# A change to a kernel

A Trainium2 kernel in Tile. Each change is traced through the code before it is run; then its result is given, and at the end why.

## The inputs

From the reference program:

~~~python
D_MODEL = 1024
BATCH = 1
SEQ = 256
DEPTH = 2
GRID_W = 64
CTX_LEN = 256
RMS_EPS = 1e-6
ROPE_BASE = 10000.0
FNET_GROUPS = 4
FNET_GROUP_DIM = 64
FNET_WIDTH = FNET_GROUPS * FNET_GROUP_DIM
NA_HEADS = 12
NA_HEAD_DIM = 64
NA_WIDTH = NA_HEADS * NA_HEAD_DIM
NA_KH = 8
NA_KW = 16
NA_KEYW = 2 * NA_KW
NA_NCB = GRID_W // NA_KW
AB_IN = FNET_WIDTH + 3 * NA_WIDTH
AB_OUT = FNET_WIDTH + NA_WIDTH
RET_HEADS = 4
RET_DK = D_MODEL // RET_HEADS
RET_DV = 2 * RET_DK
RET_QK = RET_HEADS * RET_DK
RET_V = RET_HEADS * RET_DV
RET_IN = 2 * RET_QK + 2 * RET_V
RET_CHUNK = 128
N_EXPERTS = 16
N_GROUPS = 4
EXPERTS_PER_GROUP = N_EXPERTS // N_GROUPS
TOP_K = 2
D_EXPERT = D_MODEL // 2
kernel_name = 'hybrid_fnet_natten_retnet_moe_dit'
_drawn_inputs = setup_inputs
def setup_inputs(seed: int = 0) -> dict:
    key = jax.random.key(seed)
    ks = jax.random.split(key, 20)
    n_even = (DEPTH + 1) // 2
    n_odd = DEPTH // 2
    def nrm(k, shape, scale):
        return jax.random.normal(k, shape, jnp.float32) * scale
    base_decay = -(5.0 + jnp.arange(RET_HEADS, dtype=jnp.float32)) * math.log(2.0)
    return {
        'x': nrm(ks[0], (BATCH, SEQ, D_MODEL), 1.0),
        'c': nrm(ks[1], (BATCH, D_MODEL), 1.0),
        'ctx': nrm(ks[2], (BATCH, CTX_LEN, D_MODEL), 1.0),
        'c_ctx': nrm(ks[3], (D_MODEL,), 1.0),
        'ada_w': nrm(ks[4], (DEPTH, D_MODEL, 6 * D_MODEL), 0.5 * D_MODEL ** -0.5),
        'ada_b': nrm(ks[5], (DEPTH, 6 * D_MODEL), 0.02),
        'norm_g': 1.0 + nrm(ks[6], (DEPTH, 2, D_MODEL), 0.02),
        'final_norm_g': 1.0 + nrm(ks[7], (D_MODEL,), 0.02),
        'mixab_w_in': nrm(ks[8], (n_even, D_MODEL, AB_IN), D_MODEL ** -0.5),
        'mixab_w_out': nrm(ks[9], (n_even, AB_OUT, D_MODEL), AB_OUT ** -0.5),
        'na_rpb': nrm(ks[10], (n_even, NA_HEADS, 2 * NA_KH - 1, 2 * NA_KW - 1), 0.1),
        'ret_w_in': nrm(ks[11], (n_odd, D_MODEL, RET_IN), D_MODEL ** -0.5),
        'ret_w_out': nrm(ks[12], (n_odd, RET_V, D_MODEL), RET_V ** -0.5),
        'ret_decay': base_decay[None, None, :] + nrm(ks[13], (n_odd, 2, RET_HEADS), 0.05),
        'router_w': nrm(ks[14], (D_MODEL, N_EXPERTS), D_MODEL ** -0.5),
        'router_b': nrm(ks[15], (N_EXPERTS,), 0.01),
        'moe_w1': nrm(ks[16], (DEPTH, N_EXPERTS, D_MODEL, D_EXPERT), D_MODEL ** -0.5),
        'moe_w3': nrm(ks[17], (DEPTH, N_EXPERTS, D_MODEL, D_EXPERT), D_MODEL ** -0.5),
        'moe_w2': nrm(ks[18], (DEPTH, N_EXPERTS, D_EXPERT, D_MODEL), D_EXPERT ** -0.5),
    }
def setup_inputs(seed=0):
    import zlib
    import numpy as np
    out = dict(_drawn_inputs(seed))
    spreads = {}
    factors = {'final_norm_g': 2.863, 'na_rpb': 8.0}
    for name, (base, spread) in spreads.items():
        noise = np.random.default_rng([zlib.crc32(name.encode()), seed]).standard_normal(out[name].shape)
        drawn = base * np.exp(spread * noise) if base else spread * noise
        out[name] = __import__('jax').numpy.asarray(drawn.astype(out[name].dtype))
    for name, factor in factors.items():
        out[name] = (out[name] * factor).astype(out[name].dtype)
    return out
~~~

## The kernel

This version passes the check below. Parts that the changes do not touch are left out, as marked.

~~~python
from contextlib import ExitStack
import numpy as np
import concourse.bass as bass
import concourse.tile as tile
from concourse import mybir
F32 = mybir.dt.float32
F32R = mybir.dt.float32r
BF = mybir.dt.bfloat16
I32 = mybir.dt.int32
AF = mybir.ActivationFunctionType
ALU = mybir.AluOpType
AX = mybir.AxisListType
PSUM = bass.MemoryType.PSUM
DRAM = bass.MemoryType.DRAM
D = 1024
EPS = 1e-6
NH = 12
NEG = -1.0e30
SH1, SC1, G1, SH2, SC2, G2 = range(6)
C_ID, C_W4, C_PIDX, C_SEL, C_P = 0, 128, 132, 133, 149
# ... lines 21 to 23 left out
C_W = C_CS + 512
def host_constants():
    cst = np.zeros((128, C_W), np.float32)
# ... lines 27 to 64 left out
class Net:
    def __init__(self, ctx, tc, A, out, stop=None, dbg=None):
        self.ctx, self.tc, self.nc, self.A, self.out = ctx, tc, tc.nc, A, out
# ... lines 68 to 73 left out
        self.sm = self.pool(ctx, "sm", 4)
        self.dram = self.pool(ctx, "dram", 1, space=DRAM)
        self.pre = {}
    def pool(self, es, name, bufs, **kw):
        if kw.get("space") != DRAM:
            kw.setdefault("reuse_waits", "tile")
        return es.enter_context(self.tc.tile_pool(name=name, bufs=bufs, **kw))
    def add_slots(self, es, name, n, side=None, late=False):
        p = self.pool(es, f"{name}{self.uid}", n, **({"side": side} if side else {}))
        self.uid += 1
        slots = self.ring[name]
# ... lines 85 to 88 left out
    def add_raw(self, es, n, late=False):
        self.add_slots(es, "raw", n, "right", late)
    def add_hl(self, es, n, side=None):
        self.add_slots(es, "hl", n, side)
    def next_slot(self, name):
        slots = self.ring[name]
# ... lines 95 to 101 left out
        name, idx, k0, kn, c0, cn = key
# ... lines 103 to 127 left out
    def weight(self, key, pool=0):
        if ("s", key) in self.pre:
            return self.pre.pop(("s", key))
        return self.split(self.load(key), pool)
    @staticmethod
    def wk(w, k, cs=slice(None)):
        n = w[0][0].shape[1]
        hi, lo = w[k // n]
        return hi[:, k % n, cs], lo[:, k % n, cs]
    def rsqrt(self, v):
        nc = self.nc
        n = v.shape[1]
        t = self.sm.tile([128, n], I32, tag="rs_t", name="rs_t")
        y = self.sm.tile([128, n], I32, tag="rs_y", name="rs_y")
        a = self.sm.tile([128, n], F32, tag="rs_a", name="rs_a")
        nc.vector.tensor_scalar(t, v.bitcast(I32), 1, None, ALU.logical_shift_right)
        nc.vector.tensor_scalar(y, t, -1.0, 1597463007.0, ALU.mult, ALU.add)
        yf = y.bitcast(F32)
        hv = self.sm.tile([128, n], F32, tag="rs_h", name="rs_h")
        nc.vector.tensor_scalar(hv, v, -0.5, None, ALU.mult)
        for _ in range(3):
            if n == 1:
                nc.vector.scalar_tensor_tensor(a, yf, hv, yf, ALU.mult, ALU.mult)
            else:
                nc.vector.tensor_tensor(a, yf, yf, ALU.mult)
                nc.vector.tensor_tensor(a, a, hv, ALU.mult)
            nc.vector.scalar_tensor_tensor(yf, a, 1.5, yf, ALU.add, ALU.mult)
        return yf
# ... lines 156 to 158 left out
        ss = self.sm.tile([128, n], F32, tag=f"rms_ss{n}", name="rms_ss")
# ... lines 160 to 163 left out
    def prologue(self):
        nc, A = self.nc, self.A
        c = self.const.tile([128, C_P], F32, name="cst")
        es = ExitStack()
# ... lines 168 to 171 left out
        self.cst = c
        self.ident = c[:, C_ID:C_ID + 128]
# ... lines 174 to 178 left out
        with self.tc.tile_pool(name="prop", bufs=1, space=PSUM, reuse_waits="tile") as p:
# ... lines 180 to 186 left out
        self.rb = self.const.tile([128, 16], F32, name="rb")
        nc.gpsimd.dma_start(self.rb, A["router_b"].partition_broadcast(128))
        nc.gpsimd.tensor_scalar(self.rb, self.rb, 0.5, None, ALU.add)
        self.sc = self.const.tile([128, 4, 4, 4], F32, name="sc")
        self.cb = self.const.tile([128, 3, 128], BF, name="cb")
# ... lines 192 to 198 left out
        nc, A = self.nc, self.A
        vec, ch = c // 2, c % 2
        scale = vec in (SC1, SC2)
# ... lines 202 to 206 left out
        ps = aps[0].tile([128, 512], F32, tag=aps[1], name="ada_ps")
# ... lines 208 to 223 left out
                tp = psp.tile([128, 512], F32, tag="tp", name="ada_tp")
# ... lines 225 to 234 left out
    def ada_step(self, aps, psp, n=1):
        for _ in range(n):
            if self.ada_q:
                self.ada_chunk(*self.ada_q.pop(0), aps, psp)
    def mod_bc(self, pool, layer, vec, i, tag="bc", bufs=None):
        t = pool.tile([128, D], F32, tag=tag, name=tag, bufs=bufs)
        self.nc.gpsimd.dma_start(t, self.modrow[layer, vec][i:i + 1].partition_broadcast(128))
        return t
    def mm3(self, out, lhs, rhs, first, last):
        (lh, ll), (rh, rl) = lhs, rhs
        mm = self.nc.tensor.matmul
        mm(out, lh, rh, start=first, stop=False)
        mm(out, lh, rl, start=False, stop=False)
        self.mm_last = mm(out, ll, rh, start=False, stop=last)
    def norm_scale(self, t, x):
        nc = self.nc
        ss = self.sm.tile([128, 2], F32, tag="r_ss", name="nss")
# ... lines 252 to 263 left out
        tk = slice(128 * (t % 2), 128 * (t % 2) + 128)
        for b0 in (0, 4):
            tp = psp.tile([128, 512], F32, tag="tp", name="nT")
# ... lines 267 to 282 left out
        nc, A, tc = self.nc, self.A, self.tc
# ... lines 284 to 305 left out
                            tp = psp.tile([128, 512], F32, tag="tp", name="nT")
# ... lines 307 to 357 left out
                    at = wa.tile([128, 4, 256], F32, name="at")
# ... lines 359 to 457 left out
                        tmp = wc.tile([128, 512], F32, tag="tmp", name="tmp", bufs=2)
# ... lines 459 to 521 left out
                tp = psp.tile([128, 512], F32, tag="tp", name="pT")
# ... lines 523 to 539 left out
    def decay_setup(self):
        nc, A = self.nc, self.A
        self.dmat = [self.dram.tile([128, 1024], F32, name=f"dmat{i}") for i in range(4)]
        with self.tc.tile_pool(name="dec", bufs=1, reuse_waits="tile", side="right") as s:
# ... lines 544 to 588 left out
    def transpose_split(self, src, blocks, hi, lo, psp, n=128):
        nc = self.nc
        for b0 in range(0, blocks, 4):
            tp = psp.tile([128, 512], F32, tag="tp", name="tsp")
            w = min(4, blocks - b0)
            for b in range(w):
                nc.tensor.transpose(tp[:, 128 * b:128 * b + 128], src[:, 128 * (b0 + b):128 * (b0 + b) + 128],
                                    self.ident)
            tv = tp.rearrange("p (b q) -> p b q", q=128)[:, 0:w]
            nc.scalar.activation(hi[:, b0:b0 + w], tv, AF.Copy)
# ... lines 599 to 604 stand in the diff
            hps = self.pool(es, f"moe_h{layer}", 2, space=PSUM)
            aps = self.pool(es, f"moe_a{layer}", 1, space=PSUM)
            fin = [self.ada_mm(1, c, (hps, "h"), psp) for c in self.fill]
            R = self.route(layer, NT, rp, psp)
            with self.tc.issue_after(R["dve"].ins):
# ... lines 610 to 652 stand in the diff
        self.xc = [xr.tile([128, 8, 256], F32R, name=f"r_xc{i}") for i in range(2)]
        self.kc = [xr.tile([128, 2, 256], F32R, name=f"r_kc{i}") for i in range(2)]
        self.v0 = xr.tile([128, 512], F32, name="r_v0")
        self.ret_wv = wv = [self.weight(("ret_w_in", (), 4 * i, 4, 2048, 512), 2) for i in range(2)]
        self.ret_w0 = w0 = self.weight(self.ret_keys(0)[0], 2)
        self.ada_q = [(1, c) for c in (4, 5, 6, 7, 8, 9)]
        hp = hps, "h"
        after = lambda i: self.tc.issue_after(i.ins)
        x = X["xg"]
        xms = lambda: ep.tile([128, 4, 128], F32, tag="g", name="xm")
        mm, add = self.combine(2, 15)
        last = self.norm_scale(2, x[0])
        with after(last):
            mm, add = self.combine(3, 15)
        last = self.norm_scale(3, x[1])
# ... lines 668 to 679 left out
        self.k_ctx(w0, hps.tile([128, 2, 256], F32, tag="h", name="k_ps"), slice(0, 256))
        self.ada_step(hp, psp)
    def vproj(self, ws, x, t, ps):
        tk = slice(128 * t, 128 * t + 128)
# ... lines 684 to 692 left out
        self.nc.scalar.activation(hi, src, AF.Copy, scale=scale)
# ... lines 694 to 699 left out
    def add_gated(self, t, n, ps, pool, tmp=None):
        nc, h = self.nc, self.h
        ns = slice(512 * n, 512 * n + 512)
# ... lines 703 to 706 left out
    def combine(self, t, e):
        X = self.X
        for n in range(2):
            ns = slice(512 * n, 512 * n + 512)
            acc = X["acc"].get((t, n))
            ps = X["psp"].tile([128, 512], F32, tag="tp", name="f_ps") if acc is None else acc
            e0 = X["done"][t]
            for k in range(e0, e + 1):
                S, yh, yl = X["y"][k]
                st = S[:, 128 * t:128 * t + 128]
                win = t not in X["at"]
                first = k == (e0 if win else 0)
                last = k == (e if win else 15)
                self.nc.tensor.matmul(ps, st, yh[:, ns], start=first, stop=False)
                mm = self.nc.tensor.matmul(ps, st, yl[:, ns], start=False, stop=last)
            if win and e < 15:
                f = self.facc[:, t, ns]
                if e0 == 0:
                    self.nc.vector.tensor_copy(f, ps)
                else:
                    self.nc.vector.tensor_tensor(f, f, ps, ALU.add)
            elif e == 15:
                add = self.add_gated(t, n, ps, X["ep"])
        X["done"][t] = e + 1
        return mm, (add if e == 15 else None)
    def route_setup(self, layer, NT, psp):
        nc = self.nc
        self.xd = self.dram.tile([128 * NT, D], F32, name=f"xd{layer}")
        self.rss, self.rr, self.rq, self.rf, self.xm = {}, {}, [], [], {}
# ... lines 736 to 740 left out
        ps = psp.tile([128, 512], F32, tag="tp", name="rb_ps")
# ... lines 742 to 746 left out
            pb = psp.tile([128, 512], F32, tag="tp", name="rb_bc")
            nc.tensor.matmul(pb[:, 0:16], self.ident[0:2, i:i + 1].to_broadcast([2, 128]), rows, start=True, stop=True)
            nc.vector.tensor_copy(self.rbm[i], pb[:, 0:16])
    def route_half(self, layer, wp, psp, xms=None, flush=False):
# ... lines 751 to 757 left out
    def route_part(self, layer, t, n, wp, psp, xms):
        nc = self.nc
        V = nc.vector
# ... lines 761 to 765 left out
        ns = slice(512 * n, 512 * n + 512)
        x = self.h[:, t, ns]
        xm, B2 = self.xm[t], self.B2
        st = self.st[t % len(self.st)][:, 128 * (t % 4):128 * (t % 4) + 128]
        tp = psp.tile([128, 512], F32, tag="tp", name="rT")
# ... lines 771 to 773 left out
        xT = wp.tile([128, 4, 128], F32, tag="xT2", name="xT2", bufs=2)
        nc.scalar.copy(xT, tp.rearrange("p (b q) -> p b q", q=128))
        ss = self.sm.tile([128, 2], F32, tag=f"rss{t}", name="rss", bufs=1) if n == 0 else self.rss[t]
        self.rss[t] = ss
        jk = wp.tile([128, 512], F32, tag="rjk", name="rjk", bufs=1)
        nc.scalar.activation(jk, x, AF.Square, accum_out=ss[:, n:n + 1])
# ... lines 780 to 784 left out
        def finish():
# ... lines 786 to 790 left out
            sc = self.sc[:, t].rearrange("p g l -> p (g l)")
            sp = wp.tile([128, 128], F32, tag="strips", name="strips", bufs=2)
            V.tensor_copy(sp, st)
            lg = psp.tile([128, 512], F32, tag="tp", name="lg")
            nc.tensor.matmul(lg[:, 0:16], sp, self.cst[:, C_SEL:C_SEL + 16], start=True, stop=True)
            V.scalar_tensor_tensor(sc, lg[:, 0:16], r, self.rbm[t // 2], ALU.mult, ALU.add)
            self.rt_act = nc.scalar.activation(sc, sc, AF.Tanh, scale=0.5)
            nc.scalar.activation(xm, xm, AF.Copy, scale=r)
# ... lines 799 to 804 stand in the diff
        R = {}
        sm = lambda name, shape, dt=F32: rp.tile(shape, dt, name=f"{name}_{layer}")
        sc = self.sc[:, 0:NT]
        G = [128, NT, 4, 4]
# ... lines 809 to 828 stand in the diff
        m2, o2 = first_max(b2, "b")
        V.tensor_tensor(m1, m1, m2, ALU.add)
        _, og = first_max(m1.rearrange("p (t g) -> p t g", g=4), "g")
        ogb = og[:, :, :, None].to_broadcast(G)
        of = sm("of", [128, 2, NT, 16])
# ... lines 834 to 836 left out
        sel = sm("sel", [128, NT + 1, 16], BF)
        V.memset(sel[:, NT], 0.0)
        V.tensor_tensor(sel[:, 0:NT], of[:, 0], of[:, 1], ALU.add)
        rk = psp.tile([128, 512], F32, tag="tp", name="rk")
# ... lines 841 to 845 left out
        rkv = rk[:, :n].rearrange("p (t e) -> p t e", e=16)
        va = sm("va", [128, 2, NT, 32], BF)
        vb = sm("vb", [128, 2, NT, 16], BF)
        for k in range(2):
            for t in range(NT):
# ... lines 851 to 859 stand in the diff
            V.tensor_tensor(t16[:, k], of[:, k], rkv[:, 0:NT], ALU.mult)
        V.tensor_reduce(rank, t16, AX.X, ALU.add)
        R.update(rank=rank, va=va, vb=vb)
        R["tok"] = sm("tok", [128, 16], I32)
        R["gw"] = sm("gw", [128, 16])
        oslot = [sm(f"os{i}", [128, 128], BF) for i in range(2 * NT)]
# ... lines 866 to 868 left out
        rkt = sm("rkt", [128, 1])
        V.tensor_reduce(rkt, rkv[:, NT], AX.X, ALU.max)
        R["ovf"] = sm("ovi", [128, 1], I32)
        V.tensor_scalar(R["ovf"], rkt, 128.0, None, ALU.is_gt)
        def weights():
            w = sm("wk", [128, 2, NT])
            one = sm("one", [128, NT])
            for k in range(2):
                V.tensor_tensor(t16[:, k], of[:, k], sc.rearrange("p t g l -> p t (g l)"), ALU.mult)
            V.tensor_reduce(w, t16, AX.X, ALU.add)
            V.tensor_tensor(one, w[:, 0], w[:, 1], ALU.add)
            V.reciprocal(one, one)
            for k in range(2):
                V.tensor_tensor(w[:, k], w[:, k], one, ALU.mult)
            wb = sm("wb", [128, 3, 2, NT], BF)
            for j in range(3):
                V.tensor_copy(wb[:, j], w)
                if j < 2:
                    V.tensor_tensor(w, w, wb[:, j], ALU.subtract)
            wv = R["wv"] = sm("wv", [128, 2, NT, 3, 16], BF)
            for j in range(3):
                V.tensor_tensor(wv[:, :, :, j], of, wb[:, j, :, :, None].to_broadcast([128, 2, NT, 16]), ALU.mult)
            return self.slot_weights(NT, R, psp, R["gw"], oslot)
# ... lines 892 to 894 left out
    def slots(self, NT, R, p, ps, tok, tk, oslot):
        nc = self.nc
        V = nc.vector
        tb = ps.tile([128, 512], F32, tag="tp", name="tb")
        i = 0
        for k in range(2):
            for t in range(NT):
                rk = R["rank"][:, k, t:t + 1]
                if p:
                    rs = self.sm.tile([128, 1], F32, tag="rshift", name="rshift")
                    V.tensor_scalar(rs, rk, -128.0 * p, None, ALU.add)
                    rk = rs
                V.tensor_scalar(oslot[i], self.cb[:, 2], rk, None, ALU.is_equal)
                nc.tensor.matmul(tb[:, 0:32], oslot[i], R["va"][:, k, t], start=(i == 0), stop=False)
                nc.tensor.matmul(tb[:, 0:16], oslot[i], R["vb"][:, k, t], start=False, stop=(i == 2 * NT - 1))
                i += 1
        V.tensor_copy(tk, tb[:, 16:32])
        V.scalar_tensor_tensor(tk, tk, 4194304.0, tb[:, 0:16], ALU.add, ALU.add)
        return V.tensor_copy(tok, tk)
    def slot_weights(self, NT, R, ps, gw, oslot):
        nc = self.nc
        tb = ps.tile([128, 512], F32, tag="tp", name="tbw")
# ... lines 917 to 923 left out
        nc.vector.tensor_tensor(gw, gw, tb[:, 16:32], ALU.add)
        return nc.vector.tensor_tensor(gw, gw, tb[:, 32:48], ALU.add)
    def gather(self, x, xd, idx, T):
        self.nc.gpsimd.indirect_dma_start(out=x, out_offset=None, in_=xd[:, :],
                                          in_offset=bass.IndirectOffsetOnAxis(ap=idx, axis=0),
# ... lines 929 to 964 stand in the diff
            self.gather(X["xg"][e % len(X["xg"])], self.xd, X["R"]["tok"][:, e:e + 1], X["T"])
    def e_tr(self, e):
        X = self.X
        if e < 16:
            xh, xl = X["xs"][e % 2]
            self.transpose_split(X["xg"][e % len(X["xg"])], 8, xh, xl, X["psp"])
    def e_hid(self, e, nm, half):
        X = self.X
        if e >= 16:
# ... lines 974 to 980 stand in the diff
            self.mm3(X["hs"][e, nm], (xh[:, kk], xl[:, kk]), self.wk(wt, k), kk == 0, kk == 7)
# ... lines 982 to 989 stand in the diff
        gw = R["gw"]
        self.e_hid(e, "moe_w1", 1)
        if 0 < e < 15:
            self.combine_prev(e)
        self.e_hid(e, "moe_w3", 0)
# ... lines 995 to 997 left out
        if e == 15:
            with self.tc.issue_after(self.mm_last.ins):
                self.combine_prev(e)
        g = ep.tile([128, 512], F32, tag="g", name="g")
        nc.scalar.activation(g, hs[e, "moe_w1"], AF.Silu)
        nc.vector.tensor_tensor(g, g, hs[e, "moe_w3"], ALU.mult)
# ... lines 1004 to 1010 stand in the diff
        self.e_hid(e + 1, "moe_w1", 0)
        S = ep.tile([128, T], F32R, tag="S", name="S", bufs=X["keep"])
        self.onehot(S, NT, R["tokf"][:, e:e + 1])
        yh = ep.tile([128, D], F32R, tag="yh", name="yh", bufs=X["keep"])
        yl = ep.tile([128, D], F32R, tag="yl", name="yl", bufs=X["keep"])
        X["y"][e] = S, yh, yl
        for n in range(2):
            ns = slice(512 * n, 512 * n + 512)
            wt = self.weight(("moe_w2", (layer, e), 0, 4, 512 * n, 512))
            ps = psp.tile([128, 512], F32, tag="tp", name="y_ps")
            for k in range(4):
                self.mm3(ps, (gh[:, k], gl[:, k]), self.wk(wt, k), k == 0, k == 3)
            nc.scalar.activation(yh[:, ns], ps, AF.Copy, scale=gw[:, e:e + 1])
            nc.vector.scalar_tensor_tensor(yl[:, ns], ps, gw[:, e:e + 1], yh[:, ns].bitcast(F32),
                                           ALU.mult, ALU.subtract)
    def overflow(self, rv, x, xT):
        nc, A, tc, X = self.nc, self.A, self.tc, self.X
# ... lines 1028 to 1035 stand in the diff
            tok, gw, tokf = small("ftok", I32), small("fgw"), small("ftokf")
            for p in range(1, NT):
                self.slots(NT, R, p, psp, tok, tokf, R["oslot"])
                self.slot_weights(NT, R, psp, gw, R["oslot"])
                for e in range(16):
# ... lines 1041 to 1043 left out
                        tp = psp.tile([128, 512], F32, tag="tp", name="ftp")
# ... lines 1045 to 1047 left out
                        ps = psp.tile([128, 512], F32, tag="tp", name="fh_ps")
# ... lines 1049 to 1056 left out
                        tp = psp.tile([128, 512], F32, tag="tp", name="ftp")
# ... lines 1058 to 1061 left out
                        ps = psp.tile([128, 512], F32, tag="tp", name="fy_ps")
# ... lines 1063 to 1067 left out
                    self.onehot(S, NT, tokf[:, e:e + 1])
                    for t in range(NT):
                        for n in range(2):
                            ps = psp.tile([128, 512], F32, tag="tp", name="ff_ps")
# ... lines 1072 to 1079 stand in the diff
        nc, A, tc = self.nc, self.A, self.tc
        h = self.h
        with ExitStack() as es:
            big = self.pool(es, "r_big", 1)
            psp = self.pool(es, "r_tp", 2, space=PSUM)
            xl = [big.tile([128, 8, 256], F32R, name=f"r_xl{i}") for i in range(2)]
            xs = [xl, self.xc]
            with ExitStack() as es1:
                ogp = self.pool(es1, "r_og", 1)
                og = ogp.tile([128, 2, 2048], F32, name="og")
# ... lines 1090 to 1110 left out
            with ExitStack() as es1:
# ... lines 1112 to 1116 left out
                for n in range(2):
# ... lines 1118 to 1128 left out
                    if n:
                        self.fill = (10, 11)
                        self.prefetch(self.ada_keys(1, self.fill))
                    self.route_half(1, wc, psp, xg[1:])
                    for t in range(2):
                        tmp = wc.tile([128, 512], F32, tag="tmp", name="tmp", bufs=2)
# ... lines 1135 to 1141 stand in the diff
        rope_t = wk.tile([128, 2, 2, 256], F32, name="ropet")
        nc.scalar.dma_start(rope_t, self.A["rope"].rearrange("p (c f q) -> p c f q", c=2, f=2))
        cos, sin = rope_t[:, 0], rope_t[:, 1]
        full, half = slice(0, 256), (slice(0, 64), slice(64, 128))
        def proj(ws, t, name):
            ps = mmp.tile([128, 512], F32, tag="mm", name=name)
            tk = slice(128 * (t % 2), 128 * (t % 2) + 128)
# ... lines 1149 to 1152 left out
        def weights(c0, pool=0):
            return [self.weight(("ret_w_in", (), 4 * i, 4, c0, 512), pool) for i in range(2)]
# ... lines 1155 to 1164 left out
        def vproj(ws, m, ps=None):
# ... lines 1166 to 1170 left out
        for hd in range(4):
# ... lines 1172 to 1222 left out
            for t in range(2):
# ... lines 1224 to 1229 left out
                jk = wk.tile([128, 512], F32, tag="rt", name="jk")
                nc.scalar.activation(jk, ot, AF.Square, accum_out=ss[:, t:t + 1])
            V.tensor_scalar(ss, ss, 1.0 / 512, EPS, ALU.mult, ALU.add)
            r = self.rsqrt(ss)
# ... lines 1234 to 1259 stand in the diff
    def build(self):
        self.prologue()
        self.mixer0()
        self.dump("h0", self.h)
        if self.stop == "h0":
            return
        self.ret_es = ExitStack()
        self.moe(0, 4)
        self.retention()
# ... lines 1269 to 1275 stand in the diff
    a = {k: np.asarray(v) for k, v in inputs.items()}
    for k, s in _SQUEEZE.items():
        a[k] = a[k].reshape(s)
    a["rpb"] = host_rpb(a.pop("na_rpb")[0])
# ... lines 1280 to 1290 left out
    A = {k: nc.dram_tensor("in_" + k, v.shape, mybir.dt.from_np(v.dtype), kind="ExternalInput").ap()
         for k, v in arrays.items()}
# ... lines 1293 to 1297 left out
~~~

## The check

Each version is built for the chip and then run in the instruction-level simulator with its race detector on. The run must end, and the outputs must be finite and agree with the reference within bounds. A version can fail by a data race, a semaphore race, a deadlock, NaN or inf, wrong values, a read of memory that it has not written, or a refusal by the build. The simulator fills memory that was never written with NaN and refuses most reads of bytes that still belong to an earlier tile. Tile gives a tile its slot at its first write; tiles of one tag take their slots in the order in which the code first writes them, while other ready work may be reordered; a deadlock over slots is found when the kernel is built. The race detector takes semaphore waits and drains, with what follows from them, as order. Queue order serves between TensorE's matmuls and transposes, except in the row-tile case below; on another engine it does not order a compute instruction's write after an earlier compute instruction's read, whatever the distance. It also counts as data races, when nothing orders them, two engines on one PSUM bank and 32-partition quadrant, reads included; two matmuls from different row tiles of one tiling mode into one bank and quadrant; and two Pool instructions in which different Q7 cores both read or both write the same 16 partitions, the cores being counted from each operand's start partition. A wait on an engine's compute instruction covers its earlier compute instructions. Most reads of SBUF or PSUM bytes last written under another tensor's name are refused, padding included.

## Change 1, to the kernel above

~~~diff
--- before.py
+++ after.py
@@ -599,6 +599,7 @@
             nc.vector.tensor_tensor(lo[:, b0:b0 + w], tv, hi[:, b0:b0 + w].bitcast(F32), ALU.subtract)
     def moe(self, layer, NT):
         nc = self.nc
+        assert layer == 0
         with ExitStack() as es:
             rp = self.pool(es, f"moe_r{layer}", 1)
             psp = self.pool(es, f"moe_tp{layer}", 2, space=PSUM)
@@ -610,43 +611,29 @@
                 for f in fin:
                     f()
             rv = nc.values_load(R["ovf"][0:1, 0:1], min_val=0, max_val=1)
-            if layer:
-                self.fg = rp.tile([128, D], F32, name="fng")
-                nc.gpsimd.dma_start(self.fg, self.A["final_norm_g"].partition_broadcast(128))
             self.g2 = [self.mod_bc(rp, layer, G2, i, tag=f"g2{i}") for i in range(NT // 2)]
             ep = self.pool(es, f"moe_e{layer}", 2)
             self.xs = [[ep.tile([128, 8, 128], F32R, name=f"{n}{i}", bufs=1) for n in ("xh", "xl")] for i in range(2)]
             self.facc = ep.tile([128, 2, D], F32, name="facc", bufs=1)
             last = R["dve"]
             after = lambda: (es2.enter_context(self.tc.issue_after(i.ins)) for i in (last, self.rt_act))
-            if layer:
-                self.select0(NT, R, ep, psp)
             with ExitStack() as es2:
                 list(after())
                 xg = self.experts_setup(layer, NT, R, ep, psp, hps, aps)
-                if layer:
-                    for e in range(1, len(xg)):
-                        self.e_gather(e)
-                    R["weights"]()
             self.overflow(rv, self.facc[:, 0], self.facc[:, 1])
             with ExitStack() as es2:
                 list(after())
-                if layer == 0:
-                    for e in range(len(xg)):
-                        self.e_gather(e)
-                    self.e_tr(0)
+                for e in range(len(xg)):
+                    self.e_gather(e)
+                self.e_tr(0)
                 self.e_gather(len(xg))
                 self.e_hid(0, "moe_w1", 0)
-                if layer == 0:
-                    R["weights"]()
+                R["weights"]()
                 self.expert(0)
             for e in range(1, 16):
                 self.expert(e)
             self.hx.close()
-            if layer == 0:
-                self.moe0_tail(ep, psp, hps)
-            else:
-                self.final()
+            self.moe0_tail(ep, psp, hps)
     def moe0_tail(self, ep, psp, hps):
         nc, X = self.nc, self.X
         xr = self.pool(self.ret_es, "r_ctx", 1, side="right")
@@ -799,6 +786,21 @@
             nc.gpsimd.tensor_tensor(xm, xm, B2, ALU.add)
             nc.gpsimd.dma_start(self.xd[128 * t:128 * t + 128], xm)
         return finish
+    def first_max(self, sm, v, tag):
+        V = self.nc.vector
+        w4 = self.cst[:, C_W4:C_W4 + 4]
+        if len(v.shape) == 4:
+            v = v.rearrange("p t g l -> p (t g) l")
+        n = v.shape[1]
+        m = sm("m" + tag, [128, n])
+        o = sm("o" + tag, [128, n, 4])
+        f = sm("f" + tag, [128, n])
+        V.tensor_reduce(m, v, AX.X, ALU.max)
+        V.tensor_tensor(o, v, m[:, :, None].to_broadcast([128, n, 4]), ALU.is_equal)
+        V.tensor_tensor(o, o, w4[:, None, :].to_broadcast([128, n, 4]), ALU.mult)
+        V.tensor_reduce(f, o, AX.X, ALU.max)
+        V.tensor_tensor(o, o, f[:, :, None].to_broadcast([128, n, 4]), ALU.is_equal)
+        return m, o
     def route(self, layer, NT, rp, psp):
         nc, cst = self.nc, self.cst
         V = nc.vector
@@ -809,20 +811,7 @@
         bi = sm("bi", G)
         V.scalar_tensor_tensor(bi.rearrange("p t g l -> p t (g l)"), sc.rearrange("p t g l -> p t (g l)"), 0.5,
                                self.rb[:, None, :].to_broadcast([128, NT, 16]), ALU.mult, ALU.add)
-        w4 = cst[:, C_W4:C_W4 + 4]
-        def first_max(v, tag):
-            if len(v.shape) == 4:
-                v = v.rearrange("p t g l -> p (t g) l")
-            n = v.shape[1]
-            m = sm("m" + tag, [128, n])
-            o = sm("o" + tag, [128, n, 4])
-            f = sm("f" + tag, [128, n])
-            V.tensor_reduce(m, v, AX.X, ALU.max)
-            V.tensor_tensor(o, v, m[:, :, None].to_broadcast([128, n, 4]), ALU.is_equal)
-            V.tensor_tensor(o, o, w4[:, None, :].to_broadcast([128, n, 4]), ALU.mult)
-            V.tensor_reduce(f, o, AX.X, ALU.max)
-            V.tensor_tensor(o, o, f[:, :, None].to_broadcast([128, n, 4]), ALU.is_equal)
-            return m, o
+        first_max = lambda v, tag: self.first_max(sm, v, tag)
         m1, o1 = first_max(bi, "a")
         b2 = sm("b2", [128, NT * 4, 4])
         V.scalar_tensor_tensor(b2, o1, -1.0e9, bi.rearrange("p t g l -> p (t g) l"), ALU.mult, ALU.add)
@@ -851,9 +840,6 @@
                 V.tensor_scalar(va[:, k, t, 0:16], of[:, k, t], 128.0 * t, None, ALU.mult)
         V.tensor_scalar(va[:, :, :, 16:32], of, -4194304.0, None, ALU.mult)
         V.tensor_scalar(vb, of, cst[:, C_PIDX:C_PIDX + 1], None, ALU.mult)
-        if layer:
-            R["rs0"] = sm("rs0", [128, NT])
-            V.scalar_tensor_tensor(R["rs0"], rkv[:, 0:NT, 0], 1.0, sel[:, 0:NT, 0], ALU.add, ALU.mult)
         t16 = sm("t16", [128, 2, NT, 16])
         rank = sm("rank", [128, 2, NT])
         for k in range(2):
@@ -929,36 +915,19 @@
                                           bounds_check=T - 1, oob_is_err=False)
     def experts_setup(self, layer, NT, R, ep, psp, hps, aps):
         nc = self.nc
-        xg = self.xg if layer else [ep.tile([128, D], F32, name=f"xg{i}", bufs=1) for i in range(2)]
+        xg = [ep.tile([128, D], F32, name=f"xg{i}", bufs=1) for i in range(2)]
         xs = self.xs
-        self.X = dict(layer=layer, NT=NT, T=128 * NT, R=R, ep=ep, psp=psp, hps=hps, aps=aps, xg=xg, xs=xs, hs={},
+        self.X = dict(layer=layer, NT=NT, T=128 * NT, R=R, ep=ep, psp=psp, hps=hps, aps=aps, xg=xg, xs=xs, hs={}, per=1,
                       y={}, done=[0] * NT, keep=2)
-        self.X["at"] = at = (0, 1) if layer else (2, 3)
+        self.X["at"] = at = (2, 3)
         self.X["acc"] = {(t, n): aps.tile([128, 512], F32, name=f"acc{t}{n}") for t in at for n in range(2)}
         for e in range(len(xg)):
-            if layer == 0 or e == 0:
-                nc.gpsimd.memset(xg[e], 0.0)
+            nc.gpsimd.memset(xg[e], 0.0)
         self.iota = ep.tile([128, 128 * NT], F32, name="iota", bufs=1)
         for t in range(NT):
             nc.gpsimd.tensor_scalar(self.iota[:, 128 * t:128 * t + 128], self.cb[:, 2],
                                     128.0 * t, None, ALU.add)
         return xg
-    def select0(self, NT, R, ep, psp):
-        nc = self.nc
-        xh, xl = self.xs[0]
-        P = self.facc[:, 0, 0:128 * NT].rearrange("p (t s) -> p t s", s=128)
-        for t in range(NT):
-            nc.vector.tensor_scalar(P[:, t], self.cb[:, 2], 1.0, R["rs0"][:, t:t + 1], ALU.add, ALU.is_equal)
-        for b0 in (0, 4):
-            tp = psp.tile([128, 512], F32, tag="tp", name="sel_ps")
-            for b in range(4):
-                for t in range(NT):
-                    nc.tensor.matmul(tp[:, 128 * b:128 * b + 128],
-                                     self.xm[t][:, 128 * (b0 + b):128 * (b0 + b) + 128], P[:, t],
-                                     start=(t == 0), stop=(t == NT - 1))
-            tv = tp.rearrange("p (b q) -> p b q", q=128)
-            nc.scalar.activation(xh[:, b0:b0 + 4], tv, AF.Copy)
-            nc.vector.tensor_tensor(xl[:, b0:b0 + 4], tv, xh[:, b0:b0 + 4].bitcast(F32), ALU.subtract)
     def e_gather(self, e):
         X = self.X
         if e < 16:
@@ -974,7 +943,7 @@
             return
         if half == 0:
             X["hs"][e, nm] = X["hps"].tile([128, 512], F32, tag="h", name="h_ps")
-        xh, xl = X["xs"][e % 2]
+        xh, xl = X["xs"][e // X["per"] % 2]
         wt = self.weight((nm, (X["layer"], e), 4 * half, 4, 0, 512))
         for k in range(4):
             kk = 4 * half + k
@@ -982,8 +951,7 @@
     def combine_prev(self, e):
         for t in self.X["at"]:
             self.combine(t, e - 1)
-        if self.X["layer"] == 0:
-            self.combine((e - 1) % 2, e - 1)
+        self.combine((e - 1) % 2, e - 1)
     def expert(self, e):
         nc, X = self.nc, self.X
         layer, NT, ep, psp, hs, R, T = (X[k] for k in ("layer", "NT", "ep", "psp", "hs", "R", "T"))
@@ -1004,7 +972,7 @@
         gh = ep.tile([128, 4, 128], F32R, tag="gh", name="gh")
         gl = ep.tile([128, 4, 128], F32R, tag="gl", name="gl")
         self.transpose_split(g, 4, gh, gl, psp)
-        if layer == 0 and e == 15:
+        if e == 15:
             for t in range(2):
                 for n in range(2):
                     self.add_gated(t, n, self.facc[:, t, 512 * n:512 * n + 512], ep)
@@ -1028,8 +996,7 @@
         layer, NT, T, R, ep, psp = (X[k] for k in ("layer", "NT", "T", "R", "ep", "psp"))
         xT = xT.rearrange("p (b q) -> p b q", q=128)
         with tc.If(rv > 0):
-            if layer == 0:
-                R["weights"]()
+            R["weights"]()
             fg = ep.tile([128, 512], F32, tag="g", name="fg")
             fw = ep.tile([128, 512], F32, tag="g", name="fw")
             small = lambda n, dt=F32: self.sm.tile([128, 16], dt, tag=n, name=n, bufs=1)
@@ -1072,8 +1039,7 @@
                             nc.tensor.matmul(ps, S[:, 128 * t:128 * t + 128], x[:, 512 * n:512 * n + 512],
                                              start=True, stop=True)
                             self.add_gated(t, n, ps, ep, fw)
-            if layer == 0:
-                self.slots(NT, R, 0, psp, tok, tokf, R["oslot"])
+            self.slots(NT, R, 0, psp, tok, tokf, R["oslot"])
     def ret_keys(self, hd):
         return [("ret_w_in", (), 0, 8, c0 + 256 * hd, 256) for c0 in (1024, 0)]
     def retention(self):
@@ -1135,7 +1101,10 @@
                         nc.vector.tensor_tensor(tmp, ps[t], gb[:, ns], ALU.mult)
                         nc.vector.tensor_tensor(h[:, t, ns], h[:, t, ns], tmp, ALU.add)
                         self.rq.append((t, n))
+                self.hd = self.dram.tile([256, D], F32, name="hd")
                 self.route_half(1, wc, psp, xg[1:], flush=True)
+                for t in range(2):
+                    nc.sync.dma_start(self.hd[128 * t:128 * t + 128], h[:, t])
     def ret_heads(self, wk, mmp, sp, psp, aps, xs, og):
         nc, h = self.nc, self.h
         V = nc.vector
@@ -1234,26 +1203,273 @@
             for t in range(2):
                 ot = og[:, t, 512 * hd:512 * hd + 512]
                 V.scalar_tensor_tensor(ot, ot, r[:, t:t + 1], gt[:, t], ALU.mult, ALU.mult)
-    def final(self):
+    def route1(self, NT, rp, psp):
+        nc = self.nc
+        V = nc.vector
+        R = {}
+        sm = lambda name, shape, dt=F32: rp.tile(shape, dt, name=f"{name}_1")
+        first_max = lambda v, tag: self.first_max(sm, v, tag)
+        sc = self.sc[:, 0:NT]
+        flat = lambda v: v.rearrange("p t g l -> p t (g l)")
+        G = [128, NT, 4, 4]
+        bi = sm("bi", G)
+        V.scalar_tensor_tensor(flat(bi), flat(sc), 0.5, self.rb[:, None, :].to_broadcast([128, NT, 16]),
+                               ALU.mult, ALU.add)
+        m1, o1 = first_max(bi, "a")
+        b2 = sm("b2", [128, NT * 4, 4])
+        V.scalar_tensor_tensor(b2, o1, -1.0e9, bi.rearrange("p t g l -> p (t g) l"), ALU.mult, ALU.add)
+        m2, o2 = first_max(b2, "b")
+        V.tensor_tensor(m1, m1, m2, ALU.add)
+        _, og = first_max(m1.rearrange("p (t g) -> p t g", g=4), "g")
+        sel = sm("sel", [128, NT + 1, 4], BF)
+        V.memset(sel[:, NT], 0.0)
+        V.tensor_copy(sel[:, 0:NT], og)
+        rk = psp.tile([128, 512], F32, tag="tp", name="rk")
+        n = 4 * (NT + 1)
+        nc.tensor.matmul(rk[:, :n], self.cb[:, 0], sel.rearrange("p t e -> p (t e)"), start=True, stop=False)
+        for t in range(NT):
+            nc.tensor.matmul(rk[:, 4 * (t + 1):n], self.cb[:, 1], sel[:, t:t + 1].to_broadcast([128, NT - t, 4]),
+                             start=False, stop=(t == NT - 1))
+        rkv = rk[:, :n].rearrange("p (t e) -> p t e", e=4)
+        va = R["va"] = sm("va", [128, NT, 8], BF)
+        vb = R["vb"] = sm("vb", [128, NT, 4], BF)
+        for t in range(NT):
+            V.tensor_scalar(va[:, t, 0:4], og[:, t], 128.0 * t, None, ALU.mult)
+        V.tensor_scalar(va[:, :, 4:8], og, -4194304.0, None, ALU.mult)
+        V.tensor_scalar(vb, og, self.cst[:, C_PIDX:C_PIDX + 1], None, ALU.mult)
+        R["rs0"] = sm("rs0", [128, NT])
+        V.scalar_tensor_tensor(R["rs0"], rkv[:, 0:NT, 0], 1.0, og[:, :, 0], ALU.add, ALU.mult)
+        t4 = sm("t4", [128, NT, 4])
+        rank = R["rank"] = sm("rank", [128, NT])
+        V.tensor_tensor(t4, og, rkv[:, 0:NT], ALU.mult)
+        V.tensor_reduce(rank, t4, AX.X, ALU.add)
+        R["tok"], R["tokf"] = sm("tok", [128, 4], I32), sm("tokf", [128, 4])
+        R["gw"] = sm("gw", [128, 16])
+        R["oslot"] = [sm(f"os{i}", [128, 128], BF) for i in range(NT)]
+        R["dve"] = self.slots1(NT, R, 0, psp, R["tok"], R["tokf"])
+        rkt = sm("rkt", [128, 1])
+        V.tensor_reduce(rkt, rkv[:, NT], AX.X, ALU.max)
+        R["ovf"] = sm("ovi", [128, 1], I32)
+        V.tensor_scalar(R["ovf"], rkt, 128.0, None, ALU.is_gt)
+        V.tensor_scalar(sc, sc, 0.5, 0.5, ALU.mult, ALU.add)
+        def weights():
+            ogb = og[:, :, :, None].to_broadcast(G)
+            of = sm("of", [128, 2, NT, 16])
+            t16 = sm("t16", [128, 2, NT, 16])
+            w = sm("wk", [128, 2, NT])
+            one = sm("one", [128, NT])
+            for k, o in enumerate((o1, o2)):
+                V.tensor_tensor(of[:, k].rearrange("p t (g l) -> p t g l", l=4),
+                                o.rearrange("p (t g) l -> p t g l", g=4), ogb, ALU.mult)
+                V.tensor_tensor(t16[:, k], of[:, k], flat(sc), ALU.mult)
+            V.tensor_reduce(w, t16, AX.X, ALU.add)
+            V.tensor_tensor(one, w[:, 0], w[:, 1], ALU.add)
+            V.reciprocal(one, one)
+            for k in range(2):
+                V.tensor_tensor(t16[:, k], t16[:, k], one[:, :, None].to_broadcast([128, NT, 16]), ALU.mult)
+            V.tensor_tensor(t16[:, 0], t16[:, 0], t16[:, 1], ALU.add)
+            gd = t16[:, 0]
+            wb = R["wb"] = sm("wb", [128, NT, 3, 16], BF)
+            for j in range(3):
+                V.tensor_copy(wb[:, :, j], gd)
+                if j < 2:
+                    V.tensor_tensor(gd, gd, wb[:, :, j], ALU.subtract)
+            return self.slot_weights1(NT, R, psp, R["gw"])
+        R["weights"] = weights
+        return R
+    def slots1(self, NT, R, p, psp, tok, tk):
+        nc = self.nc
+        V = nc.vector
+        tb = psp.tile([128, 512], F32, tag="tp", name="tb")
+        for t in range(NT):
+            rk = R["rank"][:, t:t + 1]
+            if p:
+                rs = self.sm.tile([128, 1], F32, tag="rshift", name="rshift")
+                V.tensor_scalar(rs, rk, -128.0 * p, None, ALU.add)
+                rk = rs
+            o = R["oslot"][t]
+            V.tensor_scalar(o, self.cb[:, 2], rk, None, ALU.is_equal)
+            nc.tensor.matmul(tb[:, 0:8], o, R["va"][:, t], start=(t == 0), stop=False)
+            nc.tensor.matmul(tb[:, 0:4], o, R["vb"][:, t], start=False, stop=(t == NT - 1))
+        V.tensor_copy(tk, tb[:, 4:8])
+        V.scalar_tensor_tensor(tk, tk, 4194304.0, tb[:, 0:4], ALU.add, ALU.add)
+        return V.tensor_copy(tok, tk)
+    def slot_weights1(self, NT, R, psp, gw):
+        nc = self.nc
+        tb = psp.tile([128, 512], F32, tag="tp", name="tbw")
+        for t in range(NT):
+            nc.tensor.matmul(tb[:, 0:48], R["oslot"][t], R["wb"][:, t].rearrange("p j e -> p (j e)"),
+                             start=(t == 0), stop=(t == NT - 1))
+        nc.vector.tensor_copy(gw, tb[:, 0:16])
+        nc.vector.tensor_tensor(gw, gw, tb[:, 16:32], ALU.add)
+        return nc.vector.tensor_tensor(gw, gw, tb[:, 32:48], ALU.add)
+    def select_group0(self, NT, R, P, psp):
+        nc = self.nc
+        xh, xl = self.xs[0]
+        for t in range(NT):
+            nc.vector.tensor_scalar(P[:, t], self.cb[:, 2], 1.0, R["rs0"][:, t:t + 1], ALU.add, ALU.is_equal)
+        for b0 in (0, 4):
+            tp = psp.tile([128, 512], F32, tag="tp", name="sel_ps")
+            for b in range(4):
+                for t in range(NT):
+                    nc.tensor.matmul(tp[:, 128 * b:128 * b + 128],
+                                     self.xm[t][:, 128 * (b0 + b):128 * (b0 + b) + 128], P[:, t],
+                                     start=(t == 0), stop=(t == NT - 1))
+            tv = tp.rearrange("p (b q) -> p b q", q=128)
+            nc.scalar.activation(xh[:, b0:b0 + 4], tv, AF.Copy)
+            nc.vector.tensor_tensor(xl[:, b0:b0 + 4], tv, xh[:, b0:b0 + 4].bitcast(F32), ALU.subtract)
+    def moe1(self):
+        nc = self.nc
+        NT = 2
+        with ExitStack() as es:
+            rp = self.pool(es, "moe_r1", 1)
+            psp = self.pool(es, "moe_tp1", 3, space=PSUM)
+            hps = self.pool(es, "moe_h1", 3, space=PSUM)
+            fin = [self.ada_mm(1, c, (hps, "h"), psp) for c in self.fill]
+            R = self.route1(NT, rp, psp)
+            with self.tc.issue_after(R["dve"].ins):
+                for f in fin:
+                    f()
+            rv = nc.values_load(R["ovf"][0:1, 0:1], min_val=0, max_val=1)
+            self.fg = rp.tile([128, D], F32, name="fng")
+            nc.gpsimd.dma_start(self.fg, self.A["final_norm_g"].partition_broadcast(128))
+            self.g2 = [self.mod_bc(rp, 1, G2, 0, tag="g20")]
+            yps = self.pool(es, "moe_y1", 1, space=PSUM)
+            ep = self.pool(es, "moe_e1", 2)
+            self.xs = [[ep.tile([128, 8, 128], F32R, name=f"{n}{i}", bufs=1) for n in ("xh", "xl")] for i in range(2)]
+            scr = ep.tile([128, 2, D], F32, name="scr", bufs=1)
+            hg = [ep.tile([128, D], F32, name=f"hg{i}", bufs=1) for i in range(4)]
+            last = R["dve"]
+            after = lambda: (es2.enter_context(self.tc.issue_after(i.ins)) for i in (last, self.rt_act))
+            self.select_group0(NT, R, scr[:, 0, 0:128 * NT].rearrange("p (t s) -> p t s", s=128), psp)
+            xg = self.xg
+            self.X = X = dict(layer=1, NT=NT, T=128 * NT, R=R, ep=ep, psp=psp, hps=hps, yps=yps, xg=xg, xs=self.xs,
+                              hs={}, per=4, hg=hg, ss=ep.tile([128, 4, 2], F32, name="oss", bufs=1))
+            with ExitStack() as es2:
+                list(after())
+                nc.gpsimd.memset(xg[0], 0.0)
+                for t in hg:
+                    nc.gpsimd.memset(t, 0.0)
+                R["weights"]()
+            self.overflow1(rv, scr)
+            with ExitStack() as es2:
+                list(after())
+                for g in range(1, 4):
+                    self.gather(xg[g - 1], self.xd, R["tok"][:, g:g + 1], 256)
+                for g in range(4):
+                    self.gather(hg[g], self.hd, R["tok"][:, g:g + 1], 256)
+                self.e_hid(0, "moe_w1", 0)
+                self.expert1(0)
+            for e in range(1, 16):
+                self.expert1(e)
+            self.hx.close()
+    def expert1(self, e):
+        nc, X = self.nc, self.X
+        ep, psp, hs, R = (X[k] for k in ("ep", "psp", "hs", "R"))
+        grp, j = e // 4, e % 4
+        self.e_hid(e, "moe_w1", 1)
+        self.e_hid(e, "moe_w3", 0)
+        if j == 2 and grp < 3:
+            xh, xl = X["xs"][(grp + 1) % 2]
+            self.transpose_split(X["xg"][grp], 8, xh, xl, psp)
+        self.e_hid(e, "moe_w3", 1)
+        g = ep.tile([128, 512], F32, tag="g", name="g")
+        nc.scalar.activation(g, hs[e, "moe_w1"], AF.Silu)
+        nc.vector.scalar_tensor_tensor(g, hs[e, "moe_w3"], R["gw"][:, e:e + 1], g, ALU.mult, ALU.mult)
+        gh = ep.tile([128, 4, 128], F32R, tag="gh", name="gh")
+        gl = ep.tile([128, 4, 128], F32R, tag="gl", name="gl")
+        self.transpose_split(g, 4, gh, gl, psp)
+        self.e_hid(e + 1, "moe_w1", 0)
+        if e == 13:
+            self.out_norm(0, 3)
+        if j == 0:
+            X["y"] = [X["yps"].tile([128, 512], F32, tag=f"y{n}", name=f"y{n}") for n in range(2)]
+        for n in range(2):
+            wt = self.weight(("moe_w2", (1, e), 0, 4, 512 * n, 512))
+            for k in range(4):
+                self.mm3(X["y"][n], (gh[:, k], gl[:, k]), self.wk(wt, k), j + k == 0, j + k == 6)
+            if j == 3:
+                self.out_half(grp, n)
+        if e == 15:
+            self.out_norm(3, 4)
+    def out_half(self, grp, n):
         nc, X = self.nc, self.X
         V = nc.vector
-        ss = [self.sm.tile([128, 2], F32, tag=f"fss{t}", name="fss", bufs=1) for t in range(2)]
-        o = X["xg"]
-        for t in range(2):
-            self.combine(t, 15)
-        nc.gpsimd.tensor_tensor(o[2], self.h[:, 0], self.fg, ALU.mult)
-        for t in range(2):
-            for n in range(2):
-                ns = slice(512 * n, 512 * n + 512)
-                nc.scalar.activation(o[t][:, ns], self.h[:, t, ns], AF.Square, accum_out=ss[t][:, n:n + 1])
-            V.tensor_scalar(ss[t][:, 0:1], ss[t][:, 0:1], 1.0 / D, EPS, ALU.mult, ALU.add)
-            V.scalar_tensor_tensor(ss[t][:, 0:1], ss[t][:, 1:2], 1.0 / D, ss[t][:, 0:1], ALU.mult, ALU.add)
-            r = self.rsqrt(ss[t][:, 0:1])
-            if t == 0:
-                nc.scalar.activation(o[t], o[2], AF.Copy, scale=r)
-            else:
-                V.scalar_tensor_tensor(o[t], self.h[:, t], r, self.fg, ALU.mult, ALU.mult)
-            (nc.sync, nc.scalar)[t].dma_start(self.out[128 * t:128 * t + 128], o[t])
+        ns = slice(512 * n, 512 * n + 512)
+        hg = X["hg"][grp][:, ns]
+        tmp = X["ep"].tile([128, 512], F32, tag="g", name="ytmp")
+        V.tensor_tensor(tmp, X["y"][n], self.g2[0][:, ns], ALU.mult)
+        V.tensor_tensor(hg, hg, tmp, ALU.add)
+        nc.scalar.activation(tmp, hg, AF.Square, accum_out=X["ss"][:, grp, n:n + 1])
+        if grp == 3 and n:
+            X["hf"] = X["ep"].tile([128, 512], F32, tag="g", name="hf")
+            V.tensor_tensor(X["hf"], hg, self.fg[:, ns], ALU.mult)
+    def out_norm(self, g0, g1):
+        nc, X, R = self.nc, self.X, self.X["R"]
+        V = nc.vector
+        v = self.sm.tile([128, g1 - g0], F32, tag="oss1", name="oss1", bufs=2)
+        V.tensor_tensor(v, X["ss"][:, g0:g1, 0], X["ss"][:, g0:g1, 1], ALU.add)
+        V.tensor_scalar(v, v, 1.0 / D, EPS, ALU.mult, ALU.add)
+        r = self.rsqrt(v)
+        for g in range(g0, g1):
+            hg, rg = X["hg"][g], r[:, g - g0:g - g0 + 1]
+            w = 512 if g == 3 else D
+            V.scalar_tensor_tensor(hg[:, 0:w], hg[:, 0:w], rg, self.fg[:, 0:w], ALU.mult, ALU.mult)
+            if g == 3:
+                nc.scalar.activation(hg[:, w:], X["hf"], AF.Copy, scale=rg)
+            self.scatter_out(hg, R["tok"][:, g:g + 1])
+    def scatter_out(self, x, idx):
+        self.nc.gpsimd.indirect_dma_start(out=self.out[:, :], out_offset=bass.IndirectOffsetOnAxis(ap=idx, axis=0),
+                                          in_=x, in_offset=None, bounds_check=255, oob_is_err=False)
+    def overflow1(self, rv, scr):
+        nc, A, tc, X = self.nc, self.A, self.tc, self.X
+        V = nc.vector
+        NT, R, ep, psp, xg, hg = (X[k] for k in ("NT", "R", "ep", "psp", "xg", "hg"))
+        x, ya, gT, hr = xg[0], xg[1], xg[2][:, 0:512].rearrange("p (b q) -> p b q", q=128), hg[0]
+        xT = scr[:, 1].rearrange("p (b q) -> p b q", q=128)
+        with tc.If(rv > 0):
+            fg = ep.tile([128, 512], F32, tag="g", name="fg")
+            fw = ep.tile([128, 512], F32, tag="g", name="fw")
+            small = lambda n, w, dt=F32: self.sm.tile([128, w], dt, tag=n, name=n, bufs=1)
+            tok, gw, tokf = small("ftok", 16, I32)[:, 0:4], small("fgw", 16), small("ftokf", 16)[:, 0:4]
+            ss = small("fss", 1)
+            self.slots1(NT, R, 1, psp, tok, tokf)
+            self.slot_weights1(NT, R, psp, gw)
+            def transposed(out, src, nb):
+                for b in range(nb):
+                    tp = psp.tile([128, 512], F32, tag="tp", name="ftp")
+                    nc.tensor.transpose(tp[:, 0:128], src[:, 128 * b:128 * b + 128], self.ident)
+                    V.tensor_copy(out[:, b], tp[:, 0:128])
+            def product(lhs, nk, w):
+                ps = psp.tile([128, 512], F32, tag="tp", name="f_ps")
+                for k in range(nk):
+                    nc.gpsimd.dma_start(fw, w(k))
+                    nc.tensor.matmul(ps, lhs[:, k], fw, start=(k == 0), stop=(k == nk - 1))
+                return ps
+            for g in range(4):
+                nc.gpsimd.memset(x, 0.0)
+                nc.gpsimd.memset(hr, 0.0)
+                nc.gpsimd.memset(ya, 0.0)
+                self.gather(x, self.xd, tok[:, g:g + 1], 256)
+                self.gather(hr, self.hd, tok[:, g:g + 1], 256)
+                transposed(xT, x, 8)
+                for e in range(4 * g, 4 * g + 4):
+                    nc.scalar.activation(fg, product(xT, 8, lambda k: A["moe_w1"][1, e, 128 * k:128 * k + 128]),
+                                         AF.Silu)
+                    ps = product(xT, 8, lambda k: A["moe_w3"][1, e, 128 * k:128 * k + 128])
+                    V.scalar_tensor_tensor(fg, ps, gw[:, e:e + 1], fg, ALU.mult, ALU.mult)
+                    transposed(gT, fg, 4)
+                    for n in range(2):
+                        ns = slice(512 * n, 512 * n + 512)
+                        ps = product(gT, 4, lambda k: A["moe_w2"][1, e, 128 * k:128 * k + 128, ns])
+                        V.tensor_tensor(ya[:, ns], ya[:, ns], ps, ALU.add)
+                V.tensor_tensor(ya, ya, self.g2[0], ALU.mult)
+                V.tensor_tensor(hr, hr, ya, ALU.add)
+                nc.scalar.activation(ya, hr, AF.Square, accum_out=ss)
+                V.tensor_scalar(ss, ss, 1.0 / D, EPS, ALU.mult, ALU.add)
+                r = self.rsqrt(ss)
+                V.scalar_tensor_tensor(hr, hr, r, self.fg, ALU.mult, ALU.mult)
+                self.scatter_out(hr, tok[:, g:g + 1])
     def dump(self, name, view):
         if name in self.dbg:
             self.nc.sync.dma_start(self.dbg[name], view)
@@ -1269,7 +1485,7 @@
         self.dump("h2", self.h[:, 0:2])
         if self.stop == "h2":
             return
-        self.moe(1, 2)
+        self.moe1()
 _SQUEEZE = {"x": (256, D), "ctx": (256, D), "mixab_w_in": (D, 2560), "mixab_w_out": (D, D),
             "ret_w_in": (D, 6144), "ret_w_out": (2048, D), "ret_decay": (2, 4)}
 def host_arrays(inputs):
~~~

### Trace

1. Hunks, in order.
- `moe`: layer 0 only. Gathers, `e_tr(0)`, `R["weights"]()` and `moe0_tail` become unconditional.
- `first_max` becomes a method with the same tags.
- `route` loses `rs0`. `experts_setup` fixes `at=(2, 3)`, memsets both `xg`, and adds `per=1`.
- `select0` goes. `e_hid` indexes `xs` by `e // per % 2`. `combine_prev`, `expert` and `overflow` lose their layer tests.
- Retention end: new DRAM tile `hd` [256, 1024], written from `h` on the sync queue.
- New for layer 1: `route1`, `slots1`, `slot_weights1`, `select_group0`, `moe1`, `expert1`, `out_half`, `out_norm`, `scatter_out`, `overflow1`. `final` is removed. `build` calls `moe1()`.

2. Layer 0. With `per=1`, `e // 1 % 2` equals `e % 2`, matching `e_tr`, which fills `xs[e % 2]`. Every removed branch is the one layer 0 never took. `route` loses only `rs0`, whose sole reader was `select0`. Layer 0 is unchanged.

3. PSUM in `moe1`: `psp` 3 banks, `hps` 3, `yps` tags `y0` and `y1` with one buffer each, 2. The sum is 8, and the old layer 1 used 2+2+4 = 8. `ada_mm` for c = 10, 11 takes two "h" slots of three, where two of two were taken before.

4. SBUF. New `ep`: xh/xl 4x4 KiB = 16, `scr` 8, `hg` 16, "g" 4, gh+gl 8, total 52 KiB plus `oss`. Old: 16 + `facc` 8 + `iota` 1 + g 4 + gh/gl 8 + S 2 + yh/yl 16 = 55 KiB. The `rp` tiles shrink (two `os` tiles, smaller `va`). Space does not grow.

5. Ranks by group. `n = 12`. The first matmul covers `rk[:, :12]` with start. For t=0 the output is `rk[:, 4:12]`, 8 columns, against a [128, 2, 4] broadcast; for t=1 it is `rk[:, 8:12]` against [128, 1, 4], with stop. `rkv[:, 2]` holds the group totals, so `ovf` is right. Each token has exactly one group, because `first_max` breaks ties by `w4`. `rank` = sum of `og*rkv` is therefore that group's rank.

6. Token table. Does the second accumulation in `slots1` keep its bits? The t=0 matmul to `tb[:, 0:8]` has start; the others do not, and they accumulate. The sums are 128t + p with -4194304 in columns 4:8. Filled slots give the token and empty ones 4194304, beyond the 255 bound. All the bf16 values are exact (powers of two and integers up to 128).

7. Weights. `oslot[t]` is one-hot in rank whatever the group, so row s of `tb` mixes tokens of four groups. Do they collide? Column e of `wb` is nonzero only for a token whose group is e//4, and ranks are unique inside a group, so no. Shapes: `ogb` from [128, 2, 4]; `one[:, :, None]` to [128, 2, 16]; `wb[:, t]` flattens to 48 columns. `sc` is turned to the sigmoid before `weights()` runs and after `bi` has read the tanh. That agrees with `rb` carrying +0.5.

8. Does overflow spoil the main pass's tables? `slots1(..., 1, ...)` overwrites `oslot`, but `R["weights"]()` runs before `overflow1`, and `R["gw"]`, `R["tok"]` and `R["tokf"]` are separate from `ftok`, `fgw`, `ftokf`. No main read of `oslot` follows.

9. Buffers `xg`. `self.xm` sits in `xg[1:]`, read by `select_group0` before anything overwrites it. `xg[0]` is memset. Gathers for g=1..3 fill `xg[0..2]`, where unfilled rows keep finite `xm` data, or overflow data if that ran. Such rows have `gw` 0, so they add 0. `hg` is memset before its gathers. No NaN row is met. `xs[0]` is built from `xm` and P and is untouched by overflow, which transposes into `scr[:, 1]`.

10. Expert loop. e=0: w1 half 1 and w3 both halves read `xs[0]`; y0 and y1 are first written with `j + k == 0` true. e=2 (j=2): `xg[0]` goes into `xs[1]`. e=3: `e_hid(4)` reads `xs[4 // 4 % 2]` = `xs[1]`, filled. `j + k == 6` holds only at j=3, k=3, where `out_half` then reads. At e=6 `xs[0]` is refilled after group 0's reads, a tracked WAR. e=15: `e_hid(16)` returns. Open groups in y0 and y1 are alone in their banks, so no other `first_mm` clears their bits, the Trainium skill's PSUM rule on zero regions.

11. Slots of "h": w1(e), w3(e), w1(e+1), three live at most of three. "g" has two: `g` is finished by its transposes before `ytmp`; after the second `ytmp` comes `hf`, then nothing until `out_norm(3, 4)` reads it. Each needed slot is freed by an earlier instruction. y tags: the next group's first write waits on `out_half`'s multiply, which waits on nothing later. No cycle.

12. `out_norm(0, 3)` at e=13: group 2 ended at e=11, so all six `ss` cells are written. `rsqrt` with n=3 takes the tensor_tensor branch. `out_norm(3, 4)`: n=1, with `hv` a [128, 1] scalar. For g=3, DVE scales columns 0:512 and ACT writes 512:1024 from `hf`; both precede the scatter. The value is (h + g2*y) * r * fg, the old formula. Each DVE instruction here has at most one PSUM input, which is legal.

13. `hd`. Both `h` halves are final after the n loop, and the two sync DMAs cover 256 rows. Readers are Pool gathers of a tracked DRAM tile, like `xd`, so a semaphore wait stands between.

14. Scatter. Could two scatters write `out` unordered? Rows are disjoint across groups, and between ranks below 128 and those above. Each token is written exactly once, and indices are unique in one DMA, as the Trainium skill asks of an indirect scatter. Empty slots are dropped by `bounds_check=255`. If the accesses count as whole-tensor writes, Tile would track them as WAW; it orders accesses through its history.

15. `overflow1`. `x`, `hr` and `ya` are memset for each group. `xT` has 8 blocks of 128, `gT` 4. `product` reloads one `fw` per k, serialised by tracking. Weight slices are [128, 512]. `ss` is written by `accum_out` before its read. `slots1` with p=1 shifts ranks by -128; ranks above 255 cannot occur with 256 tokens. Its PSUM use stays within three "tp" slots, one or two at a time.

16. `issue_after` edges run from `R["dve"]` and `rt_act`, both emitted earlier, so dependencies alone cannot close a cycle through them. Weight keys are asked in the order w1, w3, w3, w1 of the next, w2, w2. The body of the ring and expert lines 995 to 997 are left out. `self.hx.close()` stands after the last expert; `final` formerly used `h` and `xg` after it.

17. Weighing: no step leads to a fault. The riskiest new access is the indirect scatter into `out`. It closes on the one-hot group of `first_max` and on `bounds_check=255`, which make the rows disjoint and complete. The next risk is the stale `xg` rows, closed by the zero `gw`. The forecast is a pass.

Verdict before the run: it passes the check (chance of passing: 80 in 100).

### Result

The version passed the check. It also gave the right result on a Trainium2 chip.

## Why change 1 passed

A near version read memory that it had not written, or went out of bounds:

~~~text
RuntimeError: Attempt to read data for sbuf tensor xh1_16243 (id: 1520) accessed memory that's potentially conflicting with
  - g1_15646 (line 240, 
~~~

From that version to this one:

~~~diff
--- before.py
+++ after.py
@@ -918,5 +918,5 @@
         xg = [ep.tile([128, D], F32, name=f"xg{i}", bufs=1) for i in range(2)]
         xs = self.xs
-        self.X = dict(layer=layer, NT=NT, T=128 * NT, R=R, ep=ep, psp=psp, hps=hps, aps=aps, xg=xg, xs=xs, hs={},
+        self.X = dict(layer=layer, NT=NT, T=128 * NT, R=R, ep=ep, psp=psp, hps=hps, aps=aps, xg=xg, xs=xs, hs={}, per=1,
                       y={}, done=[0] * NT, keep=2)
         self.X["at"] = at = (2, 3)
@@ -944,5 +944,5 @@
         if half == 0:
             X["hs"][e, nm] = X["hps"].tile([128, 512], F32, tag="h", name="h_ps")
-        xh, xl = X["xs"][e % 2]
+        xh, xl = X["xs"][e // X["per"] % 2]
         wt = self.weight((nm, (X["layer"], e), 4 * half, 4, 0, 512))
         for k in range(4):
@@ -1345,5 +1345,5 @@
             xg = self.xg
             self.X = X = dict(layer=1, NT=NT, T=128 * NT, R=R, ep=ep, psp=psp, hps=hps, yps=yps, xg=xg, xs=self.xs,
-                              hs={}, hg=hg, ss=ep.tile([128, 4, 2], F32, name="oss", bufs=1))
+                              hs={}, per=4, hg=hg, ss=ep.tile([128, 4, 2], F32, name="oss", bufs=1))
             with ExitStack() as es2:
                 list(after())
~~~

The fragile place is which transposed activations each layer-1 expert reads. In `moe1`, `xs[0]` is filled once by `select_group0`. `xs[1]` is first written inside `expert1` at e=2, under `if j == 2 and grp < 3`.

`xh, xl = X["xs"][e // X["per"] % 2]` with `per=4` keeps experts 0 to 3 on `xs[0]`. `xs[1]` is first read by `e_hid(4, "moe_w1", 0)`, called in `expert1(3)`, after that write. The refill of `xs[0]` at e=6 follows group 0's last reads.

The near version had `e % 2`. `expert1(0)` calls `self.e_hid(e + 1, "moe_w1", 0)`, so expert 1 would take `xs[1]` before anything wrote it. The message names a read of `xh1` whose bytes still belong to `g1`, a tile from an earlier pool. Its line 240 is the `pool.tile` line of `mod_bc`, which names a tile by its tag. That the reader is the first layer-1 matmul of expert 1 is likely; the message does not name the instruction.

Layer 0 keeps `per=1`, which gives `e % 2` and matches `e_tr`. The deciding rule is the checker's: most reads of bytes still owned by an earlier tile are refused, as in the message. On a chip the near version would multiply stale data for expert 1; not run.

The trace in hindsight. The forecast was right. Step 10 decided it: it ran e=0, 2, 3, 6 and 15, and showed `xs[1]` filled at e=2 and first read through `e_hid(4)` at e=3. Step 2 closed layer 0 with `per=1`.

Step 14 leaned on a guess, "If the accesses count as whole-tensor writes". The pass shows that no race was reported between scatters. Step 16 rested on left-out lines for the weight ring and part of `expert`. The result settles that, and the slot order of "h" and "g" in step 11. Whether the `rv > 0` branch ran is not printed.

To carry over. When experts are regrouped so that several share one transposed input, check that the index choosing the double buffer changes with the group and turns to a buffer only after its fill, starting with the first call that prefetches for e + 1.
